# A change to a kernel

A Trainium2 kernel in Tile. Each change is traced through the code before it is run; then its result is given, and at the end why.

## The inputs

From the reference program:

~~~python
D_MODEL = 1024
BATCH = 1
SEQ = 1024
DEPTH = 1
N_META = 16
POOL_WIDTH = D_MODEL // 2
POOL_WINDOWS = (2, 4, 8, 16)
POOL_GROUP = POOL_WIDTH // len(POOL_WINDOWS)
N_HEADS = 8
HEAD_DIM = 64
ATTN_WIDTH = N_HEADS * HEAD_DIM
Q_BLOCK = 128
RMS_EPS = 1e-6
IN_SIZES = (POOL_WIDTH, POOL_WIDTH, ATTN_WIDTH, ATTN_WIDTH, ATTN_WIDTH, ATTN_WIDTH, N_HEADS, D_MODEL, D_MODEL)
N_IN = 2 * POOL_WIDTH + 4 * ATTN_WIDTH + N_HEADS + 2 * D_MODEL
kernel_name = "gated_pool_forgetting_attn_hybrid"
_drawn_inputs = setup_inputs
def setup_inputs(seed: int = 0) -> dict:
    key = jax.random.key(seed)
    ks = jax.random.split(key, 12)
    f0 = sum(IN_SIZES[:6])
    x = jax.random.normal(ks[0], (BATCH, SEQ, D_MODEL), jnp.float32)
    meta_tokens = jax.random.normal(ks[1], (N_META, D_MODEL), jnp.float32)
    norm_g = 1.0 + 0.02 * jax.random.normal(ks[2], (DEPTH, D_MODEL), jnp.float32)
    w_in = jax.random.normal(ks[3], (DEPTH, D_MODEL, N_IN), jnp.float32) * D_MODEL ** -0.5
    w_in = w_in.at[:, :, f0:f0 + N_HEADS].multiply(0.1)
    b_forget = (jnp.linspace(1.0, 6.0, N_HEADS, dtype=jnp.float32)[None, :]
                + 0.1 * jax.random.normal(ks[4], (DEPTH, N_HEADS), jnp.float32))
    pool_w = jax.random.normal(ks[5], (DEPTH, len(POOL_WINDOWS), POOL_GROUP, POOL_GROUP), jnp.float32) * POOL_GROUP ** -0.5
    pool_scale = 1.0 + 0.1 * jax.random.normal(ks[6], (DEPTH, POOL_WIDTH), jnp.float32)
    w_up_pool = jax.random.normal(ks[7], (DEPTH, POOL_WIDTH, D_MODEL), jnp.float32) * POOL_WIDTH ** -0.5
    w_up_attn = jax.random.normal(ks[8], (DEPTH, ATTN_WIDTH, D_MODEL), jnp.float32) * ATTN_WIDTH ** -0.5
    w_out = jax.random.normal(ks[9], (DEPTH, D_MODEL, D_MODEL), jnp.float32) * D_MODEL ** -0.5
    final_norm_g = 1.0 + 0.02 * jax.random.normal(ks[10], (D_MODEL,), jnp.float32)
    return {"x": x, "meta_tokens": meta_tokens, "norm_g": norm_g, "w_in": w_in,
            "b_forget": b_forget, "pool_w": pool_w, "pool_scale": pool_scale,
            "w_up_pool": w_up_pool, "w_up_attn": w_up_attn, "w_out": w_out,
            "final_norm_g": final_norm_g}
def setup_inputs(seed=0):
    import zlib
    import numpy as np
    out = dict(_drawn_inputs(seed))
    spreads = {}
    factors = {'meta_tokens': 5.035, 'norm_g': 6.331, 'final_norm_g': 2.922}
    for name, (base, spread) in spreads.items():
        noise = np.random.default_rng([zlib.crc32(name.encode()), seed]).standard_normal(out[name].shape)
        drawn = base * np.exp(spread * noise) if base else spread * noise
        out[name] = __import__('jax').numpy.asarray(drawn.astype(out[name].dtype))
    for name, factor in factors.items():
        out[name] = (out[name] * factor).astype(out[name].dtype)
    return out
~~~

## The kernel

This version passes the check below. Parts that the changes do not touch are left out, as marked.

~~~python
from contextlib import ExitStack
import concourse.bass as bass
import concourse.tile as tile
from concourse import mybir
from concourse._compat import with_exitstack
from concourse.masks import make_identity
F32 = mybir.dt.float32
F32R = mybir.dt.float32r
AF = mybir.ActivationFunctionType
ALU = mybir.AluOpType
AX = mybir.AxisListType
D = 1024
NM = 16
SEQ = 1024
L = NM + SEQ
KO = D // 128
H = 8
EPS = 1e-6
NEG = -1e30
KB = 128
NB = 9
KS = tuple(min(KB * b, L - KB) for b in range(NB))
OWN = L - KB * (NB - 1)
COL_U, COL_Z, COL_Q, COL_K, COL_V, COL_ZA = 0, 512, 1024, 1536, 2048, 2560
COL_F, COL_GP, COL_GA = 3072, 3080, 4104
PIECES = ((0, 384), (384, 768), (768, 1040))
HROW = 1088
PADS = {"lead": 32, "rest": 0}
HALVES = ((0, 512), (512, 1024))
PJ, PT = 3, 2
PACE = 1.67
LATENCY = 1800.0
LAT2 = 1600.0
LM1, LM2 = 1400.0, 3200.0
FIRST = 2200.0
NPH = 3
LAG = 2
NRC = 2
EVAC = (((0, 1),), ((0,), (1,)))
WARM = (4, 0)
def r32(ap):
    return ap.bitcast(F32)
def mm_ns(n):
    return max(n * 0.4219, 107.0)
@with_exitstack
def tile_hybrid_block(ctx, tc, x, meta, norm_g, w_in, b_forget, pool_w, pool_scale,
# ... lines 47 to 54 left out
    PS = bass.MemoryType.PSUM
    def fill_up(pool, name):
        if PADS[name]:
            pool.tile([128, PADS[name] // 4], F32, name=name, bufs=1)
    cst = ctx.enter_context(tc.tile_pool(name="cst", bufs=1))
    HX = ExitStack()
    hp = HX.enter_context(tc.tile_pool(name="hp", bufs=1, side="right"))
    fill_up(cst, "lead")
    wp = ctx.enter_context(tc.tile_pool(name="wp", bufs=2))
    gp = ctx.enter_context(tc.tile_pool(name="gp", bufs=13))
    stg = ctx.enter_context(tc.tile_pool(name="stg", bufs=2))
    sm = ctx.enter_context(tc.tile_pool(name="sm", bufs=2))
    fill_up(sm, "rest")
    A = ExitStack()
    ap_ = A.enter_context(tc.tile_pool(name="ap", bufs=1))
    at_ = A.enter_context(tc.tile_pool(name="at", bufs=1))
    dr = ctx.enter_context(tc.tile_pool(name="dr", bufs=1, space=bass.MemoryType.DRAM))
    pj = ctx.enter_context(tc.tile_pool(name="pj", bufs=PJ, space=PS))
    psT = ctx.enter_context(tc.tile_pool(name="psT", bufs=PT, space=PS))
    G_, P_ = ExitStack(), ExitStack()
    psG = G_.enter_context(tc.tile_pool(name="psG", bufs=1, space=PS))
    ctx.enter_context(tc.manual_schedule(engines={mybir.EngineType.PE}))
    ident = at_.tile([128, 128], F32, name="ident")
    make_identity(nc, ident)
    epsp = cst.tile([128, 1], F32, name="epsp")
    nc.vector.memset(epsp, -0.5)
    mask = at_.tile([KB, KB], F32, name="mask")
# ... lines 82 to 84 left out
    tail = at_.tile([KB, OWN], F32, name="tail")
# ... lines 86 to 90 left out
    own = at_.tile([KB, 1], F32, name="own")
# ... lines 92 to 94 left out
    negc = at_.tile([KB, NB, H], F32, name="negc")
    psc = cst.tile([128, 4], F32, name="psc")
    bfb = at_.tile([128, H], F32, name="bfb")
    def after(ins, prev):
        tc.add_manual_dep(ins.ins, prev.ins.name,
                          mybir.DependencyInfo(mybir.DependencyClass.NoSync, mybir.DependencyReason.DATA),
                          reason="order")
    def behind(ins, prev):
        tc.add_manual_dep(ins.ins, prev.ins.name,
                          mybir.DependencyInfo(mybir.DependencyClass.Sync, mybir.DependencyReason.DATA),
                          reason="wait")
    def rstd_of(ss):
        n = ss.shape[0]
        r = sm.tile([128, 1], F32, name="rstd", bufs=4)
        nc.gpsimd.tensor_scalar(r[:n], ss, EPS, None, op0=ALU.add)
        nc.gpsimd.tensor_tensor(r[:n], r[:n], epsp[:n], op=ALU.pow)
        return r
    hx = [[hp.tile([128, 4, HROW], F32R, name=f"{n}{j}")[:, :, :L] for n in ("hh", "hl")] for j in range(2)]
# ... lines 113 to 115 left out
    def pool_tt(out, x, y, op):
        for c in range(0, out.shape[-1], 256):
            ins = nc.gpsimd.tensor_tensor(out[:, c:c + 256], x[:, c:c + 256], y[:, c:c + 256], op=op)
        return ins
    def tt(out, x, y, op, eng):
        if eng is nc.gpsimd:
            pool_tt(out, x, y, op)
        else:
            eng.tensor_tensor(out, x, y, op=op)
    los = []
    def split_w(srcs, pool=None, tags=("wh", "wl")):
        raw = wp.tile([128, KO, 128], F32, name="raw")
# ... lines 128 to 131 left out
        hi = (pool or wp).tile([128, KO, 128], F32R, name="whi", tag=tags[0])
        lo = (pool or wp).tile([128, KO, 128], F32R, name="wlo", tag=tags[1])
# ... lines 134 to 139 left out
    def w_chunk(col, **kw):
        return split_w([w_in2[:, :, col:col + 128]], **kw)
    def g_mm3(ps, terms):
        seq = [(lh, rh) for lh, ll, rh, rl in terms] + [(lh, rl) for lh, ll, rh, rl in terms] + \
              [(ll, rh) for lh, ll, rh, rl in terms]
        n = ps.shape[-1]
        for i, (a, b) in enumerate(seq):
            nc.tensor.matmul(ps, a, b, start=(i == 0), stop=(i == len(seq) - 1))
            yield mm_ns(n)
    def g_proj(w, t0, t1):
        wh, wl = w
        ps = pj.tile([128, 512], F32, name="pj")[:, :t1 - t0]
        yield from g_mm3(ps, [(wh[:, k, :], wl[:, k, :], hh[k][:, t0:t1], hl[k][:, t0:t1]) for k in range(KO)])
        return ps
    def run(g):
        for _ in g:
            pass
    gb = [psG.tile([128, 512], F32, name=f"gb{j}") for j in range(2)]
    junk = gp.tile([128, D], F32, name="junk", tag="g")
    def norm_load(i):
        c0 = i * 128
        n = min(128, L - c0)
        xt = ap_.tile([128, D], F32, name="xt", tag="s", bufs=6)
        nc.sync.dma_start(xt[:n], meta if n < 128 else x2[c0:c0 + n, :])
        return xt
    def norm_stat(xt, n):
        ss = sm.tile([128, 1], F32, name="ss")
        nc.scalar.activation(junk[:n], xt[:n], AF.Square, scale=D ** -0.5, accum_out=ss[:n])
        return rstd_of(ss[:n])
    def norm_scale(xt, n, r):
        for j, (c0, c1) in enumerate(HALVES):
            nc.vector.scalar_tensor_tensor(xt[:n, c0:c1], xt[:n, c0:c1], r[:n], gb[j][:n],
                                           op0=ALU.mult, op1=ALU.mult)
    def norm_t(i0, xt, n, parts=(0, 1)):
        c0 = i0 * 128
        if n < 128:
            both = psT.tile([128, KO, n], F32, name="pt")
# ... lines 177 to 184 left out
        for j in parts:
            if (2 * i0 + j) % 3 == 2:
                pt = psG.tile([128, 4, 128], F32, name="pn")
            else:
                pt = psT.tile([128, 4, 128], F32, name="pt")
# ... lines 190 to 195 left out
    QA, KA, QL, V, VT, Y = {}, {}, {}, {}, {}, {}
    def rows(e):
        return slice(64 * e, 64 * e + 64), slice(64 - 64 * e, 128 - 64 * e)
    def zero_q(p):
        for e in range(2):
            nc.gpsimd.memset(r32(QL[p, e])[rows(e)[1]], 0.0)
    def alloc_q(p, zero=True):
        for e in range(2):
            QA[p, e] = gp.tile([128, SEQ], F32R, name="qa", tag="g")
            QL[p, e] = gp.tile([128, SEQ], F32R, name="ql", tag="g")
        if zero:
            zero_q(p)
    def alloc_k(p):
        for e in range(2):
            KA[p, e] = gp.tile([128, L], F32R, name="ka", tag="g")
    def keys_of(t0, t1):
        r = [(0, min(t1, SEQ) - t0, t0 + NM)]
        if t1 > SEQ:
            r.append((SEQ - t0, t1 - t0, 0))
        return [(slice(a, b), slice(d, d + b - a)) for a, b, d in r]
    def q_piece(p, w, c0, c1):
        ps = yield from g_proj(w, c0, c1)
        def hi(e, r):
            nc.scalar.activation(QA[p, e][r, c0:c1], ps[rows(e)[0]], AF.Copy, scale=0.125)
        def lo(e):
            a, _ = rows(e)
            nc.vector.scalar_tensor_tensor(QL[p, e][a, c0:c1], ps[a], 0.125, r32(QA[p, e][a, c0:c1]),
                                           op0=ALU.mult, op1=ALU.subtract)
        for group in EVAC[p > 0]:
# ... lines 225 to 228 left out
            for e in group:
                lo(e)
                if p:
                    hi(e, rows(e)[1])
    def k_piece(p, w, t0, t1):
        ps = yield from g_proj(w, t0, t1)
        for group in EVAC[p > 0]:
            for e in group:
                a, o = rows(e)
                for c, d in keys_of(t0, t1):
                    nc.scalar.activation(KA[p, e][a, d], ps[a, c], AF.Copy)
            for e in group:
                a, o = rows(e)
                for c, d in keys_of(t0, t1):
                    nc.vector.tensor_tensor(KA[p, e][o, d], ps[a, c], r32(KA[p, e][a, d]), op=ALU.subtract)
    def v_piece(p, w, t0, t1):
        ps = yield from g_proj(w, t0, t1)
        for c, d in keys_of(t0, t1):
            nc.scalar.activation(VT[p][:, d], ps[:, c], AF.Copy)
    def v_alloc(p):
        for e in range(2):
            V[p, e] = ap_.tile([KB, NB, 2, 64], F32R, name="V", bufs=3)
    def v_blocks(p, *parts):
        pt = pj.tile([128, 4, 2, 64], F32, name="pj")
# ... lines 253 to 266 left out
    def f_q(p):
        w = w_chunk(COL_Q + p * 128)
        alloc_q(p)
        for c0, c1 in HALVES:
            yield from q_piece(p, w, c0, c1)
    def f_k(p):
        w = w_chunk(COL_K + p * 128)
        alloc_k(p)
        for c0, c1 in PIECES:
            yield from k_piece(p, w, c0, c1)
    def f_v(p):
        w = w_chunk(COL_V + p * 128)
        VT[p] = gp.tile([128, L], F32, name="vt", tag="g")
        v_alloc(p)
        for c0, c1 in PIECES:
            yield from v_piece(p, w, c0, c1)
            if c0:
                yield from v_blocks(p, {384: (1, 3), 768: (3, 6)}[c0])
    spill, stores, evacs = {}, [], []
    def f_raw(key, col):
        w = w_chunk(col)
        dt = dr.tile([128, SEQ], F32, name=f"sp_{key[0]}{key[1]}")
        spill[key] = dt
        for c0, c1 in HALVES:
            ps = yield from g_proj(w, c0, c1)
            st = stg.tile([128, 512], F32, name="st")
            evacs.append(nc.scalar.activation(st, ps, AF.Copy))
            stores.append(nc.sync.dma_start(dt[:, c0:c1], st))
    def f_u(g):
        w = w_chunk(COL_U + g * 128)
        dt = dr.tile([128, L], F32, name=f"sp_u{g}")
        spill["u", g] = dt
        for c0, c1 in PIECES:
            ps = yield from g_proj(w, c0, c1)
            st = stg.tile([128, 512], F32, name="st")[:, :c1 - c0]
            nc.scalar.activation(st, ps, AF.Copy)
            for c, d in keys_of(c0, c1):
                last = nc.sync.dma_start(dt[:, d], st[:, c])
            stores.append(last)
    class Fill:
        def __init__(self):
            self.must, self.free, self.debt, self.now, self.cur, self.last = [], [], 0.0, 0, None, None
        def add(self, name, g, gate=0, apart=False):
            self.must.append((name, g, gate, apart))
        def add_free(self, g):
            self.free.append(("free", g, 0, False))
        def _step(self):
# ... lines 314 to 323 left out
            except StopIteration:
                self.last, self.cur = self.cur[0], None
                return 0.0
        def pull(self, ns):
            self.debt += ns
            while self.debt > 0:
                c = self._step()
                if c is None:
                    self.debt = 0.0
                    return
                self.debt -= c
        def until(self, *names):
            while any(m[0] in names for m in self.must) or (self.cur is not None and self.cur[0] in names):
                assert self._step() is not None
            self.debt = min(self.debt, 0.0)
        def drain(self):
            while self._step() is not None:
                pass
    F = Fill()
    SM = ExitStack()
    SM.enter_context(tc.manual_schedule())
    onesr = ap_.tile([128, 128], F32R, name="onesr", tag="neg", bufs=2)
    nc.vector.memset(r32(onesr), 1.0)
    grow = gp.tile([1, D], F32, name="grow", tag="g")
# ... lines 348 to 350 left out
    warm = psG.tile([128, 4, 128], F32, name="pn")
    def warm_up(n):
        for _ in range(n):
            nc.tensor.matmul(warm, onesr, onesr[:, None, :].to_broadcast([128, 4, 128]), start=True, stop=True)
# ... lines 355 to 358 left out
    def load_raw(col, pool=None, tag="raw", parts=1):
        raw = (pool or wp).tile([128, KO, 128], F32, name="raw", tag=tag)
        for k in range(0, KO, KO // parts):
            nc.sync.dma_start(raw[:, k:k + KO // parts], w_in2[:, k:k + KO // parts, col:col + 128])
        return raw
    def split_hi(raw, pool, tag):
        hi = pool.tile([128, KO, 128], F32R, name="whi", tag=tag)
        nc.scalar.activation(hi, raw, AF.Copy)
        return hi
    def split_lo(raw, hi, pool, tag):
        lo = pool.tile([128, KO, 128], F32R, name="wlo", tag=tag)
        nc.gpsimd.tensor_tensor(lo, raw, r32(hi), op=ALU.subtract)
        return hi, lo
# ... lines 372 to 377 left out
    def ntok(i):
        return min(128, L - 128 * i)
# ... lines 380 to 383 left out
    wq = [wp.tile([128, KO, 128], F32R, name=n, tag=t) for n, t in (("whi", "wh"), ("wlo", "wl"))]
# ... lines 385 to 397 left out
    for t0, t1 in ((0, 256), (256, 512), (512, 768), (768, L)):
        todo += [("q", t0, min(t1, SEQ)), ("k", t0, t1), ("v", t0, t1)]
    for n, (kind, t0, t1) in enumerate(todo):
# ... lines 401 to 412 left out
        if n == 0:
            hv_ = split_hi(rv, gp, "g")
            wv = split_lo(rv, hv_, gp, "g")
            VT[0] = gp.tile([128, L], F32, name="vt", tag="g")
# ... lines 417 to 422 left out
        if n == 4:
            wf = at_.tile([128, KO, H], F32, name="wf", bufs=1)
            nc.sync.dma_start(wf, w_in2[:, :, COL_F:COL_F + H])
        if n == 8:
            wfs = at_.tile([128, KO, 2 * H], F32R, name="wfs", bufs=1)
# ... lines 428 to 432 left out
    psS = P_.enter_context(tc.tile_pool(name="psS", bufs=2, space=PS, reuse_waits="tile"))
    psO = P_.enter_context(tc.tile_pool(name="psO", bufs=1, space=PS, reuse_waits="tile"))
# ... lines 435 to 437 left out
    def gates():
        fT = gp.tile([16, L], F32, name="fT", tag="g")
        tri = gp.tile([KB, 2, KB], F32, name="tri", tag="g")
# ... lines 441 to 443 left out
        for t0, t1 in PIECES:
            ps = pj.tile([128, 512], F32, name="pj")
# ... lines 446 to 451 left out
        pt = psT.tile([128, 512], F32, name="pt")
        for b in range(NB):
            nc.tensor.transpose(pt[:, b * 16:(b + 1) * 16], fT[:, KS[b]:KS[b] + KB], ident[:16, :16])
        fz = sm.tile([KB, 384], F32, name="fz", bufs=1)
        z, lf, u, d, one = [fz[:, n * NB * H:(n + 1) * NB * H].rearrange("p (b h) -> p b h", h=H) for n in range(5)]
        car = at_.tile([KB, NB, H], F32, name="car", bufs=1)
# ... lines 458 to 475 left out
        nc.vector.tensor_scalar(lf[:, NB - 1, :], lf[:, NB - 1, :], own, None, op0=ALU.mult)
        F.pull(8 * LATENCY)
        pc = psT.tile([128, 512], F32, name="pt")
        lff = lf.rearrange("p b h -> p (b h)")
# ... lines 480 to 484 left out
        nc.vector.tensor_tensor(negc, car, pc[:KB, :NB * H].rearrange("p (b h) -> p b h", h=H), op=ALU.add)
        F.pull(LATENCY)
    pw = wp.tile([128, KO, 128], F32, name="raw")[:, :4]
    nc.sync.dma_start(pw, pool_w[0].rearrange("g c d -> c g d"))
    pwh = sm.tile([128, 4, 128], F32R, name="pwh", bufs=1)
    pwl = sm.tile([128, 4, 128], F32R, name="pwl", bufs=1)
    exps, dves = [], []
    sums = dr.tile([16, 128, 16], F32, name="sums")
    recs = dr.tile([256, 32], F32, name="recs")
    for p in range(4):
        for n in ("y", "y2"):
            spill[n, p] = dr.tile([128, SEQ], F32, name=f"sp_{n}{p}")
    TD = {n: dr.tile([512, 512], F32, name=f"td{n}") for n in (1, 2, 3, 4, 5)}
    WB = {"11": w_out[0][:512, :512], "12": w_out[0][:512, 512:], "21": w_out[0][512:, :512], "22": w_out[0][512:, 512:]}
    GS = {n: dr.tile([512, 768], F32, name=f"gs{n}") for n in (1, 2, 3, 4, 5)}
    GB = {f"{r + 1}{c + 1}": (w_in[0][512 * r:512 * r + 512, z:z + 512], w_in[0][512 * r:512 * r + 512, g:g + 256])
          for r in range(2) for c, (z, g) in enumerate(((COL_ZA, COL_GA + 512), (COL_Z, COL_GA + 768)))}
    for j in range(4, 8):
        spill["ga", j] = dr.tile([128, SEQ], F32, name=f"sp_ga{j}")
    HS = {n: dr.tile([512, 512], F32, name=f"hs{n}") for n in ("11", "22", "l11", "l22", "A", "B", "C", "X")}
    accs = []
    def hblock(d, blk):
        r, c = int(blk[0]) - 1, int(blk[1]) - 1
        return r32(d[c][:, :, 512 * r:512 * r + 512])
    def rows_of(t):
        return t.rearrange("(k p) c -> p k c", p=128)
    def put(dst, src):
        after(nc.sync.dma_start(dst, src), stores[-1])
    def put_g(dst, src):
        put(dst[:, :512], src[0])
        put(dst[:, 512:], src[1])
    def add(dst, src):
        d, r = [t.rearrange("r c -> (r c)").rearrange("(p m) -> p m", m=2048) for t in (dst, src)]
        behind(nc.gpsimd.dma_start(d, r, accum_op=ALU.add, max_dma_last_dim=8192), trs[-1])
    trs = []
    def put_h(n):
        put(rows_of(HS[n]), hblock(hh4, n))
        put(rows_of(HS["l" + n]), hblock(hl4, n))
    def put_neg(blk, k, *dsts):
        t = ap_.tile([128, 512], F32, name="neg", bufs=2)
        after(nc.scalar.activation(t, hblock(hh4, blk)[:, k], AF.Copy, scale=-1.0), exps[-1])
        for c in range(0, 512, 256):
            sub = nc.gpsimd.tensor_tensor(t[:, c:c + 256], t[:, c:c + 256], hblock(hl4, blk)[:, k, c:c + 256],
                                          op=ALU.subtract)
            after(sub, accs[-1])
        for d in dsts:
            put(HS[d][128 * k:128 * k + 128], t)
    def n21(k):
        put_neg("21", k, "X", "A")
    def n12(k):
        put_neg("12", k, "C")
    def add_y(p):
        d, r = [spill[n, p].rearrange("(p k) c -> p (k c)", k=2) for n in ("y", "y2")]
        behind(nc.gpsimd.dma_start(d, r, accum_op=ALU.add, max_dma_last_dim=8192), trs[-1])
    SUMS = {
# ... lines 540 to 555 left out
    def sums_of(i):
        for fn, *args in SUMS.get(i, []):
            fn(*args)
    GSRC = [GB["11"], GB["21"], GS[2], GS[1], GB["22"], GS[3], GS[4]]
    def gsrc(n, q):
        if n in (2, 3, 5, 6):
            return GSRC[n][:, {"a": 0, "b": 256, "g": 512}[q]:][:, :256]
        return GSRC[n][1] if q == "g" else GSRC[n][0][:, 256 * (q == "b"):][:, :256]
    HSRC = [None, None, HS["B"], HS["A"], HS["C"], HS["X"], HS["22"]]
    class Unit:
        def __init__(self, p, e, half):
            self.p, self.e, self.half = p, e, half
            self.q0 = 512 * half
            self.t0 = NM + self.q0
            self.nb = 5 if half == 0 else NB
            self.kb = [KB] * self.nb
            self.c0 = [max(0, b * KB - self.t0) for b in range(self.nb)]
            self.S, self.P = [], {}
        def a_steps(self):
            for b in range(self.nb):
                w = 512 - self.c0[b]
                yield w, 1.04 * w + 70, 2 * mm_ns(w), (lambda b=b: self.qk(b))
        def c_steps(self):
            for b in range(self.nb):
                w = 512 - self.c0[b]
                yield w, 1.75 * w + 130, 2 * mm_ns(w), (lambda b=b: self.soft(b))
        def qk(self, b):
            p, e, q0, t0, kb, c0 = self.p, self.e, self.q0, self.t0, self.kb[b], self.c0[b]
            h = 2 * p + e
            ka, qa, ql = KA[p, e], QA[p, e], QL[p, e]
            d1 = max(0, min(512, b * KB + KB - t0))
            own_keys = b == NB - 1
            if b == 0:
                self.m = psT.tile([KB, 512], F32, name="pt")
            m = self.m
            if b % 2 == 0:
                self.st = ap_.tile([KB, 2, 512], F32, name="S", tag="s", bufs=6)
            s = self.st[:, b % 2, :]
            self.S.append(s)
            ps = psS.tile([128, 512], F32, name="ps")
            k0 = KS[b]
            nc.tensor.matmul(ps[:kb, c0:], ka[:, k0:k0 + kb], qa[:, q0 + c0:q0 + 512], start=True, stop=False)
            nc.tensor.matmul(ps[:kb, c0:], ka[:, k0:k0 + kb], ql[:, q0 + c0:q0 + 512], start=False, stop=True)
            nb_ = negc[:kb, b, h:h + 1]
            f0 = max(d1, c0)
            if d1 > c0:
                j = t0 + c0 - b * KB
                mk = tail if own_keys else mask[:, j:j + d1 - c0]
                nc.vector.scalar_tensor_tensor(s[:kb, c0:d1], ps[:kb, c0:d1], nb_, mk, op0=ALU.add, op1=ALU.add)
            if f0 < 512:
                nc.scalar.activation(s[:kb, f0:], ps[:kb, f0:], AF.Identity, bias=nb_)
            S0 = self.S[0]
            if b == 0:
                nc.scalar.activation(m, S0, AF.Copy)
            else:
                nc.vector.tensor_tensor(m[:kb, c0:], m[:kb, c0:], s[:kb, c0:], op=ALU.max)
        def maxes(self, extra=0.0, hook=None):
            F.pull(LM1 + extra)
            mt = ap_.tile([KB, 512], F32, name="mt")
            tr = nc.vector.transpose(mt, self.m)
            if hook is not None:
                hook(tr)
            r, r2 = self.m[:, :16], self.m[:, 16:32]
            x, y, mx = [sm.tile([128, 16], F32, name=n) for n in ("mx", "my", "mz")]
# ... lines 620 to 626 left out
            self.pm = psT.tile([128, 512], F32, name="pt")
            nc.vector.transpose(self.pm, mx[:, :, None].to_broadcast([128, 16, 32]))
            F.pull(LM2)
        def soft(self, b):
            kb, c0 = self.kb[b], self.c0[b]
            s = self.S[b]
            if b == 0:
                self.po = psO.tile([128, 512], F32, name="po")
                self.acc = ap_.tile([KB, 512], F32, name="acc", bufs=2)
            nc.vector.tensor_tensor(s[:kb, c0:], s[:kb, c0:], self.pm[:kb, c0:], op=ALU.subtract)
            exps.append(nc.scalar.activation(s[:kb, c0:], s[:kb, c0:], AF.Exp))
            ph = ap_.tile([128, 512], F32R, name="ph", bufs=NPH)
            pl = ap_.tile([128, 512], F32R, name="pl", bufs=NPH)
            nc.scalar.activation(ph[:kb, c0:], s[:kb, c0:], AF.Copy)
            dves.append(nc.vector.tensor_tensor(pl[:kb, c0:], s[:kb, c0:], r32(ph[:kb, c0:]), op=ALU.subtract))
            self.P[b] = (ph, pl)
            acc, S0 = self.acc, self.S[0]
            if b == 1:
                if c0:
                    nc.gpsimd.tensor_copy(acc[:, :c0], S0[:, :c0])
                accs.append(nc.gpsimd.tensor_tensor(acc[:, c0:], S0[:, c0:], s[:, c0:], op=ALU.add))
            elif b > 1:
                accs.append(nc.gpsimd.tensor_tensor(acc[:kb, c0:], acc[:kb, c0:], s[:kb, c0:], op=ALU.add))
            if b >= LAG:
                self.av(b - LAG)
        def av(self, b):
            kb, c0 = self.kb[b], self.c0[b]
            v = V[self.p, self.e][:kb, b].rearrange("p j d -> p (j d)")
            for i, r in enumerate(self.P.pop(b)):
                nc.tensor.matmul(self.po[:, c0:], v, r[:kb, c0:], start=(b == 0 and i == 0),
                                 stop=(b == self.nb - 1 and i == 1))
        def finish(self):
            hr, lr = rows(self.e)
            po, acc = self.po, self.acc
            t = ap_.tile([128, 512], F32, name="t")
            if self.p == 3:
# ... lines 663 to 666 left out
            for n, part in (("y", hr), ("y2", lr))[:1 if self.p == 3 else 2]:
                nc.sync.dma_start(spill[n, self.p][hr, self.q0:self.q0 + 512], t[part])
            at = ap_.tile([KB, 512], F32, name="mt")
            after(nc.vector.transpose(at, acc), dves[-1])
            r = sm.tile([128, 16], F32, name="sr")
            nc.vector.tensor_reduce(r, at.rearrange("p (j b) -> p j b", b=32), axis=AX.X, op=ALU.add)
            nc.sync.dma_start(sums[4 * self.p + 2 * self.e + self.half], r)
    def merged(a, c):
        out_ = []
        for lst in (a, c):
            tot = sum(s[0] for s in lst) or 1
            acc = 0.0
            for s in lst:
                out_.append(((acc + 0.5 * s[0]) / tot, s))
                acc += s[0]
        for _, (w, dve, pe, f) in sorted(out_, key=lambda t: t[0]):
            f()
            F.pull(max(0.0, PACE * dve - pe))
    cols = {"gp": COL_GP, "ga": COL_GA, "za": COL_ZA, "zp": COL_Z}
    raws = [(n, j) for n, c in (("gp", 8), ("ga", 4)) for j in range(c)]
    for g in (3, 2, 1, 0):
# ... lines 688 to 690 left out
    def pair_fill(p):
        if p < 4:
            F.add(f"q{p}", f_q(p))
            F.add(f"k{p}", f_k(p))
            F.add(f"v{p}", f_v(p), 4 * p - 2)
            F.add(f"v{p}", v_blocks(p, (6, 9), (0, 1)), 4 * p - 2, apart=True)
# ... lines 697 to 699 left out
    def sums_at(i, tr):
        trs.append(tr)
        sums_of(i)
        if i % 4 == 1 and i > 1:
            add_y(i // 4 - 1)
    units = [Unit(p, e, half) for p in range(4) for e in range(2) for half in range(2)]
    merged(list(units[0].a_steps()), [])
    units[0].maxes(FIRST)
    for i, u in enumerate(units):
        nxt = units[i + 1] if i + 1 < 16 else None
        F.now = i
# ... lines 711 to 713 left out
        for b in range(u.nb - LAG, u.nb):
            F.pull(LATENCY)
            u.av(b)
        if i == 1:
            after(nc.scalar.activation(pwh, pw, AF.Copy), exps[-1])
            nc.gpsimd.tensor_tensor(pwl, pw, r32(pwh), op=ALU.subtract)
        if nxt is not None:
            nxt.maxes(hook=lambda tr: sums_at(i, tr))
        u.finish()
        if i == 13:
            g_raw0 = [gp.tile([128, 2, 512], F32, name="graw", tag="g") for _ in range(2)]
            for k in range(2):
                put(g_raw0[k], rows_of(GSRC[0][0])[:, 2 * k:2 * k + 2])
        if i == 14:
            g_w0 = [[gp.tile([128, 2, 512], F32R, name="gw0", tag="g") for _ in range(2)] for _ in range(2)]
            for k in range(2):
                after(nc.scalar.activation(g_w0[0][k], g_raw0[k], AF.Copy), exps[-1])
                for c in range(0, 2):
                    for h0 in (0, 256):
                        after(nc.gpsimd.tensor_tensor(g_w0[1][k][:, c, h0:h0 + 256], g_raw0[k][:, c, h0:h0 + 256],
                                                      r32(g_w0[0][k][:, c, h0:h0 + 256]), op=ALU.subtract), accs[-1])
        if nxt is not None and nxt.p != u.p:
            F.until(f"v{nxt.p}")
            pair_fill(nxt.p + 1)
    F.drain()
    last_dve = dves[-1]
    A.close()
    P_.close()
    bp = ctx.enter_context(tc.tile_pool(name="bp", bufs=1, reuse_waits="tile"))
    p8 = ctx.enter_context(tc.tile_pool(name="p8", bufs=3, space=PS, reuse_waits="tile"))
    def btile(name, dt=F32, tag="b"):
        return bp.tile([128, SEQ], dt, name=name, tag=tag, bufs=8)
    def bank():
        cnt[0] += 1
        return (pj if cnt[0] % 2 else p8).tile([128, 512], F32, name="pj")
    cnt = [0]
    ypl = {}
    def pool_mm(g):
        yh = hq.tile([128, SEQ], F32R, name="yh", tag="w")
        yl = hq.tile([128, SEQ], F32R, name="yl", tag="w")
        plh, pll = chains[g][1:]
        for c0, c1 in HALVES:
            ps = p8.tile([128, 512], F32, name="pj")
# ... lines 757 to 765 left out
    def attn_in(p):
        y = gp.tile([128, SEQ], F32, name="y", tag="g")
        nc.sync.dma_start(y, spill["y", p])
        Y[p] = y
    RC = {}
    def rc_in(p):
        RC[p] = rc = gp.tile([128, SEQ], F32, name="rc", tag="g")
        for e in range(2):
            rw = recs.rearrange("(h c) r -> h (c r)", h=H)[4 * e + p:4 * e + p + 1]
            nc.sync.dma_start(rc[rows(e)[0]], rw.to_broadcast([64, SEQ]))
    def attn_norm(p):
        nc.vector.tensor_tensor(Y[p], Y[p], RC[p], op=ALU.mult)
    def attn_out(p):
        nc.vector.tensor_tensor(Y[p], Y[p], za[p], op=ALU.mult)
        yh = hq.tile([128, SEQ], F32R, name="yah", tag="h")
        yl = hq.tile([128, SEQ], F32R, name="yal", tag="h")
        nc.scalar.activation(yh, Y[p], AF.Copy)
        nc.vector.tensor_tensor(yl, Y[p], r32(yh), op=ALU.subtract)
        ya.append((yh, yl))
    def pool_chain(g):
        u = U[g]
        win = 2 << g
        s, lo = u, 0
        step = 1
        bufs2 = [gp.tile([128, L], F32, name="s2", tag="g") for _ in range(2 if g else 1)]
        i = 0
        while step < win:
            n = bufs2[i % len(bufs2)]
            add = nc.vector.tensor_tensor(n[:, lo + step:], s[:, lo + step:], s[:, lo:L - step], op=ALU.add)
            if g == 3 and not i:
                after(add, last_dve)
            s, lo = n, lo + step
            step *= 2
            i += 1
            yield
        nc.vector.scalar_tensor_tensor(u[:, NM:], s[:, NM:], 1.0 / win, u[:, NM:], op0=ALU.mult, op1=ALU.subtract)
        chains[g] = [u]
        yield
    def pool_split(g):
        u = chains[g][0]
        plh, pll = [gp.tile([128, SEQ], F32R, name=n, tag="g") for n in ("plh", "pll")]
        nc.scalar.activation(plh, u[:, NM:], AF.Copy)
        nc.vector.tensor_tensor(pll, u[:, NM:], r32(plh), op=ALU.subtract)
        chains[g] += [plh, pll]
    fin = sm.tile([128, 384], F32, name="fin", tag="fz", bufs=1)
# ... lines 811 to 813 left out
    def sums_in():
        for p in range(4):
            nc.sync.dma_start(lall[32 * p:32 * p + 32],
                              sums[4 * p:4 * p + 4].rearrange("u (a r) j -> r u a j", r=32))
    def sums_out():
        nc.vector.tensor_reduce(rall.rearrange("p (u j) -> p u j", u=4), lall.rearrange("p u a j -> p u j a"),
                                axis=AX.X, op=ALU.add)
        nc.vector.reciprocal(rall, rall)
        nc.vector.transpose(fin[:, 320:], rall)
        nc.sync.dma_start(recs.rearrange("(b p) r -> p b r", p=128), rect)
    chains, ya, zp, za = {}, [], {}, {}
    raw_h, op_h, op_w, raw_w = {}, {}, {}, {}
    for n in range(2):
        op_h[n] = [[d[n][:, 2 * k:2 * k + 2, :512] for k in range(2)] for d in (hh4, hl4)]
    def pair_in(n, q):
        raw_w[n, q] = wp.tile([128, 4, 256], F32, name="graw", tag="raw")
        nc.sync.dma_start(raw_w[n, q], rows_of(gsrc(n, q)))
    def h_in(n):
        raw_h[n] = [wp.tile([128, 2, 512], F32, name="hraw", tag=t) for t in ("wh", "wl")]
        for k in range(2):
            nc.sync.dma_start(raw_h[n][k], rows_of(HSRC[n])[:, 2 * k:2 * k + 2])
    def w_split(e):
        n, i = e
        raw = raw_w[n, "aabbgg"[i]][:, :, 128 * (i % 2):][:, :, :128]
        op = bp.tile([128, 2, 4, 128], F32R, name="gw", tag="y", bufs=6)
        op_w[e] = op
        nc.scalar.activation(op[:, 0], raw, AF.Copy)
        if splits[0] % 3 == 2:
            nc.vector.tensor_tensor(op[:, 1], raw, r32(op[:, 0]), op=ALU.subtract)
        else:
            for k in (0, 2):
                nc.gpsimd.tensor_tensor(op[:, 1, k:k + 2], raw[:, k:k + 2], r32(op[:, 0, k:k + 2]), op=ALU.subtract)
        splits[0] += 1
    splits = [0]
    def h_split(n):
        op_h[n] = [[hq.tile([128, 2, 512], F32R, name="gh", tag="h") for _ in range(2)] for _ in range(2)]
        hi, lo = op_h[n]
        for k in range(2):
            nc.scalar.activation(hi[k], raw_h[n][k], AF.Copy, scale=-1.0 if n == 2 else 1.0)
        for k in range(2):
            if n == 2:
                nc.vector.scalar_tensor_tensor(lo[k], raw_h[n][k], -1.0, r32(hi[k]), op0=ALU.mult, op1=ALU.subtract)
            else:
                nc.vector.tensor_tensor(lo[k], raw_h[n][k], r32(hi[k]), op=ALU.subtract)
    def stat(n, i, p, k):
        if n == 0 and i < 4:
            return g_w0[p][k // 2][:, k % 2, i * 128:(i + 1) * 128]
        return op_w[n, i][:, p, k]
    ga_ = [pool.tile([128, 512], F32, name=n) for pool, n in ((pj, "pj"), (pj, "pj"), (pj, "pj"), (psT, "pt"))]
    gb_ = [pool.tile([128, 512], F32, name=n) for pool, n in ((p8, "pj"), (p8, "pj"), (p8, "pj"), (psT, "pt"))]
    T0_, T1_ = slice(0, 512), slice(512, 1024)
# ... lines 865 to 880 left out
    def keep(dst, ps):
        evacs.append(nc.scalar.activation(dst, ps, AF.Copy))
    def silu(z, ps, scale=1.0):
        evacs.append(nc.scalar.activation(z, ps, AF.Silu, scale=scale))
    def plus_(dst, ps, a=None):
        return nc.vector.tensor_tensor(dst, ps, dst if a is None else a, op=ALU.add)
    later = []
    def g_store(j, half, src):
        later.append((spill["ga", j][:, half], src))
    def g_flush():
        while later:
            nc.sync.dma_start(*later.pop(0))
    def stage():
        return stg.tile([128, 512], F32, name="st")
    def evict(e):
        n, i = e
        ps = onto[e]
        if i < 4:
# ... lines 899 to 910 left out
            elif n == 5:
                plus_(zp[i][:, T1_], ps)
                silu(zp[i][:, T1_], zp[i][:, T1_], -1.0)
            else:
                silu(za[i][:, T1_], ps)
            return
        x, r = [t[:, i - 4] for t in XE]
        if n == 0:
            keep(x, ps)
        elif n in (1, 6):
            st = stage()
            plus_(st, ps, x)
            g_store(i, T0_ if n == 1 else T1_, st)
        elif n == 2:
            plus_(x, ps)
        elif n == 3:
            keep(r, ps)
        elif n == 4:
            st = stage()
            plus_(st, ps, x)
            plus_(st, r)
            g_store(i + 2, T0_, st)
        else:
            plus_(x, ps)
            plus_(r, x)
            g_store(i + 2, T1_, r)
    for i in range(4):
        za[i], zp[i] = btile("za"), btile("zp")
    XE = [bp.tile([128, 2, 512], F32, name=n, tag="xe", bufs=2) for n in ("gx", "ge")]
    U = {}
    def u_in(g):
        U[g] = gp.tile([128, L], F32, name="u", tag="g")
        nc.sync.dma_start(U[g], spill["u", g])
    pairs = [(0, "g")] + [(n, q) for n in range(1, 7) for q in {5: "bag", 6: "gba"}.get(n, "abg")]
    pair_in(*pairs.pop(0))
    u_in(3)
    pair_in(*pairs.pop(0))
    h_in(2)
    u_in(2)
    run(pool_chain(3))
    M2 = ExitStack()
    M2.enter_context(tc.manual_schedule())
    sums_in()
    halves = {}
    def split_next(e):
        w_split(e)
        q = e[0], "aabbgg"[e[1]]
        halves[q] = halves.get(q, 0) + 1
        if halves[q] == 2 and pairs:
            pair_in(*pairs.pop(0))
    c0_ = pool_chain(0)
    def open_hq():
        nonlocal hq
        HX.close()
        hq = ctx.enter_context(tc.tile_pool(name="hq", bufs=8, side="right", reuse_waits="tile"))
    def pad_hq():
        hq.tile([128, SEQ], F32, name="wpad", tag="w")
        hq.tile([128, SEQ], F32, name="pad", bufs=1)
    def steps_of(g):
        return lambda: next(g, None)
    c2_, c1_ = pool_chain(2), pool_chain(1)
    hq = None
    before = {
        (1, 3): [open_hq, lambda: h_split(2), lambda: h_in(4), lambda: pad_hq()],
    }
    extra = {
        (0, 0): [lambda: u_in(1), lambda: u_in(0), lambda: h_in(3), sums_out],
        (0, 1): [steps_of(c2_)],
        (0, 2): [steps_of(c2_), steps_of(c2_)],
        (0, 3): [steps_of(c2_)],
        (0, 4): [steps_of(c1_)],
        (0, 5): [steps_of(c1_), steps_of(c1_)],
        (1, 0): [steps_of(c0_), lambda: attn_in(0)],
        (1, 1): [steps_of(c0_), lambda: attn_in(1), lambda: rc_in(0)],
        (1, 4): [lambda: h_split(3), lambda: h_in(5)],
        (1, 5): [lambda: rc_in(1), lambda: attn_in(2)],
        (2, 0): [lambda: attn_in(3)],
        (2, 2): [lambda: attn_norm(0)],
        (2, 4): [lambda: attn_norm(1)],
        (2, 5): [lambda: rc_in(2), lambda: rc_in(3)],
        (3, 1): [lambda: h_split(4), lambda: h_in(6)],
        (3, 3): [lambda: pool_split(3)],
        (3, 4): [lambda: attn_norm(2)],
        (3, 5): [lambda: pool_split(2)],
        (4, 1): [lambda: h_split(5)],
        (4, 3): [lambda: attn_norm(3)],
        (4, 5): [lambda: pool_split(1)],
        (5, 3): [lambda: h_split(6)],
        (5, 1): [lambda: pool_split(0)],
        (5, 0): [lambda: silu(za[0][:, T0_], za[0][:, T0_]), lambda: silu(za[1][:, T0_], za[1][:, T0_])],
        (5, 4): [lambda: silu(za[2][:, T0_], za[2][:, T0_]), lambda: silu(za[3][:, T0_], za[3][:, T0_])],
    }
    AH = 4
# ... lines 1004 to 1022 left out
    def up_weights(j, a):
        raw = wp.tile([128, 4, 128], F32, name="rawu", tag="raw")
        nc.sync.dma_start(raw, (wup_p, wup_a)[a][:, :, j * 128:(j + 1) * 128])
        wh = wp.tile([128, 4, 128], F32R, name="whu", tag="wh")
        wl = wp.tile([128, 4, 128], F32R, name="wlu", tag="wl")
        last = nc.scalar.activation(wh, raw, AF.Copy)
        nc.vector.tensor_tensor(wl, raw, r32(wh), op=ALU.subtract)
        return wh, wl, last
    def gate_row(j, a):
        t = btile("rl")
        nc.sync.dma_start(t, spill[("gp", "ga")[a], j])
        return t
    def up(j, a, ws, sg_, prev=None):
# ... lines 1036 to 1041 left out
        if a:
            G[j] = gp.tile([128, SEQ], F32, name="G", tag="g")
# ... lines 1044 to 1064 left out
    W = {}
    T_ = (slice(0, 512), slice(512, 1024))
    WSRC = [WB["11"], WB["21"], TD[2], TD[1], TD[3], WB["22"], TD[4]]
    def w_load(n, h):
        tag, bufs = ("xe", 2) if (2 * n + h) % 8 > 5 else ("y", 6)
        W[n, h] = bp.tile([128, 2, 512], F32, name="W", tag=tag, bufs=bufs)
        return nc.sync.dma_start(W[n, h], WSRC[n].rearrange("(k p) c -> p k c", p=128)[:, 2 * h:2 * h + 2])
    def wk(n, k):
        return W[n, k // 2][:, k % 2, :]
    def operand(tag):
        return [[hq.tile([128, 2, 512], F32R, name="op" + tag, tag=tag) for _ in range(2)] for _ in range(2)]
    def pick(op_, k, n):
        return op_[n][k // 2][:, k % 2, :]
    def split_op(op_, k, src, neg=False):
        h_ = pick(op_, k, 0)
        if neg:
            nc.scalar.activation(h_, src, AF.Copy, scale=-1.0)
            return nc.vector.scalar_tensor_tensor(pick(op_, k, 1), src, -1.0, r32(h_), op0=ALU.mult, op1=ALU.subtract)
        nc.scalar.activation(h_, src, AF.Copy)
        return nc.vector.tensor_tensor(pick(op_, k, 1), src, r32(h_), op=ALU.subtract)
    X3 = [gp.tile([128, 2, 512], F32, name="X3", tag="g") for _ in range(2)]
    def side(d, k, blk):
        r, c = {"11": (0, 0), "12": (0, 1), "21": (1, 0), "22": (1, 1)}[blk]
        return d[k + 4 * c][:, T_[r]]
    def s_first(k):
        tt(X3[k // 2][:, k % 2, :], side(G, k, "11"), side(G, k, "21"), ALU.subtract, nc.gpsimd)
    def s_second(k):
        tt(side(G, k, "21"), side(G, k, "22"), side(G, k, "21"), ALU.subtract, nc.vector)
        tt(side(G, k, "11"), side(G, k, "21"), side(G, k, "11"), ALU.add, nc.vector)
    def s_third(k, prev):
        for c in range(0, 512, 256):
            g12, g11 = [side(G, k, b)[:, c:c + 256] for b in ("12", "11")]
            behind(nc.gpsimd.tensor_tensor(g12, g11, g12, op=ALU.subtract), prev)
# ... lines 1098 to 1125 left out
    fgb = gp.tile([128, D], F32, name="fgb", tag="g")
# ... lines 1127 to 1131 left out
    bk = [pool.tile([128, 512], F32, name=n) for pool, n in
# ... lines 1133 to 1135 left out
    def prod(ps, A_, B_, i, start, c0=0, c1=512):
        n = 0
        for p, q in ((0, 0), (0, 1), (1, 0)):
            for k in range(4):
                nc.tensor.matmul(ps, pick(A_, k, p)[:, i * 128:(i + 1) * 128], pick(B_, k, q)[:, c0:c1],
                                 start=start and n == 0, stop=n == 11, skip_group_check=True)
                n += 1
    def plus(r, c0, ps):
        part = xr[r][:, c0:c0 + ps.shape[-1]]
        if c0 < 512:
            return part, nc.vector.tensor_tensor(part, ps, part, op=ALU.add)
        return part, nc.vector.tensor_tensor(part, part, ps, op=ALU.subtract)
    def gain(r, c0, c1, eng):
        tt(xr[r][:, c0:c1], xr[r][:, c0:c1], fgb[:, c0:c1], ALU.mult, eng)
    def arrive(r, c0, ps):
        part, add = plus(r, c0, ps)
        if r not in cnts:
            sss[r] = sm.tile([128, 4], F32, name="sso", bufs=8)
            tots[r] = sm.tile([128, 1], F32, name="sst", bufs=8)
# ... lines 1155 to 1157 left out
        sq = stg.tile([128, 512], F32, name="sq", tag="st")
# ... lines 1159 to 1165 left out
    def store(r, c):
        o, t = wp.tile([128, D], F32, name="o", tag=("wh", "wl")[r % 2]), tots[r]
        rr = slice(r * 128, (r + 1) * 128)
        nc.gpsimd.tensor_tensor(t, t, epsp, op=ALU.pow)
        (a0, a1), (b0, b1) = HALVES[c], HALVES[1 - c]
        after(nc.vector.scalar_tensor_tensor(o[:, a0:a1], xr[r][:, a0:a1], t, fgb[:, a0:a1],
                                             op0=ALU.mult, op1=ALU.mult), marks[-1][0])
        nc.sync.dma_start(o2[rr, a0:a1], o[:, a0:a1])
        after(nc.scalar.activation(o[:, b0:b1], xr[r][:, b0:b1], AF.Copy, scale=t), marks[-1][1])
        nc.scalar.dma_start(o2[rr, b0:b1], o[:, b0:b1])
    srcs = ["11", "12", "11", "21", None, "12", "22"]
    ops, lows = {0: (opA, opB)}, {}
    def prep(n):
        A_, B_ = operand("wh"[n % 2]), operand("wh"[n % 2])
# ... lines 1180 to 1224 left out
_INS = ['x', 'meta_tokens', 'norm_g', 'w_in', 'b_forget', 'pool_w', 'pool_scale',
        'w_up_pool', 'w_up_attn', 'w_out', 'final_norm_g']
_OUTS = [((1, 1024, 1024), 'float32')]
def kernel(**inputs):
# ... lines 1229 to 1235 left out
    for name in _INS:
        a = _np.ascontiguousarray(inputs[name])
        arrays[f"in_{name}_dram"] = a
        args.append(nc.dram_tensor(f"in_{name}_dram", a.shape, _mybir.dt.from_np(a.dtype), kind="ExternalInput").ap())
    for i, (shape, dtype) in enumerate(_OUTS):
        dt = _mybir.dt.from_np(_np.dtype(dtype))
        args.append(nc.dram_tensor(f"out_{i}_dram", shape, dt, kind="ExternalOutput").ap())
# ... lines 1243 to 1248 left out
~~~

## The check

Each version is built for the chip and then run in the instruction-level simulator with its race detector on. The run must end, and the outputs must be finite and agree with the reference within bounds. A version can fail by a data race, a semaphore race, a deadlock, NaN or inf, wrong values, a read of memory that it has not written, or a refusal by the build. The simulator fills memory that was never written with NaN and refuses most reads of bytes that still belong to an earlier tile. Tile gives a tile its slot at its first write; tiles of one tag take their slots in the order in which the code first writes them, while other ready work may be reordered; a deadlock over slots is found when the kernel is built.

## Change 1, to the kernel above

~~~diff
--- before.py
+++ after.py
@@ -28,10 +28,11 @@
 PADS = {"lead": 32, "rest": 0}
 HALVES = ((0, 512), (512, 1024))
 PJ, PT = 3, 2
-PACE = 1.67
+PACE = 1.0
 LATENCY = 1800.0
 LAT2 = 1600.0
-LM1, LM2 = 1400.0, 3200.0
+LM1, LM2 = 1400.0, 1800.0
+TAIL = 900.0
 FIRST = 2200.0
 NPH = 3
 LAG = 2
@@ -489,7 +490,8 @@
     pwh = sm.tile([128, 4, 128], F32R, name="pwh", bufs=1)
     pwl = sm.tile([128, 4, 128], F32R, name="pwl", bufs=1)
     exps, dves = [], []
-    sums = dr.tile([16, 128, 16], F32, name="sums")
+    sums = dr.tile([128, 16, 16], F32, name="sums")
+    accd = dr.tile([128, 16, 512], F32, name="accd")
     recs = dr.tile([256, 32], F32, name="recs")
     for p in range(4):
         for n in ("y", "y2"):
@@ -574,11 +576,11 @@
         def a_steps(self):
             for b in range(self.nb):
                 w = 512 - self.c0[b]
-                yield w, 1.04 * w + 70, 2 * mm_ns(w), (lambda b=b: self.qk(b))
+                yield w, 1.05 * w + 165 + 300 * (b * KB + KB > self.t0), 2 * mm_ns(w), (lambda b=b: self.qk(b))
         def c_steps(self):
             for b in range(self.nb):
                 w = 512 - self.c0[b]
-                yield w, 1.75 * w + 130, 2 * mm_ns(w), (lambda b=b: self.soft(b))
+                yield w, 2.6 * w + 376, 2 * mm_ns(w), (lambda b=b: self.soft(b))
         def qk(self, b):
             p, e, q0, t0, kb, c0 = self.p, self.e, self.q0, self.t0, self.kb[b], self.c0[b]
             h = 2 * p + e
@@ -666,11 +668,7 @@
                 nc.scalar.activation(t, po, AF.Copy)
             for n, part in (("y", hr), ("y2", lr))[:1 if self.p == 3 else 2]:
                 nc.sync.dma_start(spill[n, self.p][hr, self.q0:self.q0 + 512], t[part])
-            at = ap_.tile([KB, 512], F32, name="mt")
-            after(nc.vector.transpose(at, acc), dves[-1])
-            r = sm.tile([128, 16], F32, name="sr")
-            nc.vector.tensor_reduce(r, at.rearrange("p (j b) -> p j b", b=32), axis=AX.X, op=ALU.add)
-            nc.sync.dma_start(sums[4 * self.p + 2 * self.e + self.half], r)
+            nc.sync.dma_start(accd[:, 4 * self.p + 2 * self.e + self.half], acc)
     def merged(a, c):
         out_ = []
         for lst in (a, c):
@@ -712,7 +710,7 @@
             F.until(f"q{nxt.p}", f"k{nxt.p}")
         merged(list(nxt.a_steps()) if nxt else [], list(u.c_steps()))
         for b in range(u.nb - LAG, u.nb):
-            F.pull(LATENCY)
+            F.pull(TAIL)
             u.av(b)
         if i == 1:
             after(nc.scalar.activation(pwh, pw, AF.Copy), exps[-1])
@@ -811,10 +809,22 @@
     lall = fin[:, :256].rearrange("p (u a j) -> p u a j", u=4, a=4)
     rall = fin[:, 256:320]
     rect = fin[:, 320:].rearrange("p (b r) -> p b r", b=2)
+    def acc_in(k):
+        nc.sync.dma_start(zp[k % 2].rearrange("p (u c) -> p u c", u=2), accd[:, 2 * k:2 * k + 2])
+    def acc_sum(k):
+        at = zp[2 + k % 2]
+        sall = XE[1][:, 0, :256].rearrange("p (u j) -> p u j", j=16)
+        nc.vector.transpose(at, zp[k % 2])
+        nc.vector.tensor_reduce(sall[:, 2 * k:2 * k + 2].rearrange("p u j -> p (u j)"),
+                                at.rearrange("p (j b) -> p j b", b=32), axis=AX.X, op=ALU.add)
+        if k + 2 < 8:
+            acc_in(k + 2)
+        if k == 7:
+            nc.sync.dma_start(sums, sall)
     def sums_in():
         for p in range(4):
             nc.sync.dma_start(lall[32 * p:32 * p + 32],
-                              sums[4 * p:4 * p + 4].rearrange("u (a r) j -> r u a j", r=32))
+                              sums[:, 4 * p:4 * p + 4].rearrange("(a r) u j -> r u a j", r=32))
     def sums_out():
         nc.vector.tensor_reduce(rall.rearrange("p (u j) -> p u j", u=4), lall.rearrange("p u a j -> p u j a"),
                                 axis=AX.X, op=ALU.add)
@@ -944,13 +954,14 @@
     pairs = [(0, "g")] + [(n, q) for n in range(1, 7) for q in {5: "bag", 6: "gba"}.get(n, "abg")]
     pair_in(*pairs.pop(0))
     u_in(3)
+    acc_in(0)
+    acc_in(1)
     pair_in(*pairs.pop(0))
     h_in(2)
     u_in(2)
     run(pool_chain(3))
     M2 = ExitStack()
     M2.enter_context(tc.manual_schedule())
-    sums_in()
     halves = {}
     def split_next(e):
         w_split(e)
@@ -974,31 +985,33 @@
         (1, 3): [open_hq, lambda: h_split(2), lambda: h_in(4), lambda: pad_hq()],
     }
     extra = {
-        (0, 0): [lambda: u_in(1), lambda: u_in(0), lambda: h_in(3), sums_out],
-        (0, 1): [steps_of(c2_)],
-        (0, 2): [steps_of(c2_), steps_of(c2_)],
-        (0, 3): [steps_of(c2_)],
-        (0, 4): [steps_of(c1_)],
-        (0, 5): [steps_of(c1_), steps_of(c1_)],
-        (1, 0): [steps_of(c0_), lambda: attn_in(0)],
-        (1, 1): [steps_of(c0_), lambda: attn_in(1), lambda: rc_in(0)],
-        (1, 4): [lambda: h_split(3), lambda: h_in(5)],
-        (1, 5): [lambda: rc_in(1), lambda: attn_in(2)],
-        (2, 0): [lambda: attn_in(3)],
-        (2, 2): [lambda: attn_norm(0)],
-        (2, 4): [lambda: attn_norm(1)],
-        (2, 5): [lambda: rc_in(2), lambda: rc_in(3)],
+        (0, 0): [lambda: acc_sum(0), lambda: u_in(1), steps_of(c2_)],
+        (0, 1): [lambda: acc_sum(1), lambda: u_in(0), steps_of(c2_)],
+        (0, 2): [lambda: acc_sum(2), lambda: h_in(3), steps_of(c2_)],
+        (0, 3): [lambda: acc_sum(3), steps_of(c2_)],
+        (0, 4): [lambda: acc_sum(4), steps_of(c1_)],
+        (0, 5): [lambda: acc_sum(5), steps_of(c1_)],
+        (1, 0): [lambda: acc_sum(6), steps_of(c1_)],
+        (1, 1): [lambda: acc_sum(7), lambda: attn_in(0)],
+        (1, 2): [lambda: attn_in(1)],
+        (1, 4): [lambda: h_split(3), lambda: h_in(5), sums_in],
+        (1, 5): [lambda: attn_in(2)],
+        (2, 0): [sums_out, steps_of(c0_), lambda: attn_in(3)],
+        (2, 1): [steps_of(c0_)],
+        (2, 3): [lambda: rc_in(0), lambda: rc_in(1)],
+        (3, 0): [lambda: attn_norm(0)],
         (3, 1): [lambda: h_split(4), lambda: h_in(6)],
-        (3, 3): [lambda: pool_split(3)],
-        (3, 4): [lambda: attn_norm(2)],
+        (3, 2): [lambda: attn_norm(1)],
+        (3, 3): [lambda: pool_split(3), lambda: rc_in(2), lambda: rc_in(3)],
         (3, 5): [lambda: pool_split(2)],
         (4, 1): [lambda: h_split(5)],
-        (4, 3): [lambda: attn_norm(3)],
+        (4, 3): [lambda: attn_norm(2)],
         (4, 5): [lambda: pool_split(1)],
         (5, 3): [lambda: h_split(6)],
         (5, 1): [lambda: pool_split(0)],
         (5, 0): [lambda: silu(za[0][:, T0_], za[0][:, T0_]), lambda: silu(za[1][:, T0_], za[1][:, T0_])],
-        (5, 4): [lambda: silu(za[2][:, T0_], za[2][:, T0_]), lambda: silu(za[3][:, T0_], za[3][:, T0_])],
+        (5, 4): [lambda: silu(za[2][:, T0_], za[2][:, T0_]), lambda: silu(za[3][:, T0_], za[3][:, T0_]),
+                 lambda: attn_norm(3)],
     }
     AH = 4
     for e in order[4:AH]:
~~~

### Trace

1. The diff, hunk by hunk.
 - Constants: `PACE` 1.67 to 1.0, `LM2` 3200 to 1800, new `TAIL`. These feed `F.pull` only.
 - DRAM: `sums` becomes [128, 16, 16]; new `accd` is [128, 16, 512].
 - `a_steps`, `c_steps`: new cost numbers for `merged`.
 - `finish`: the per-unit transpose and reduce (tags "mt", "sr") go; `acc` is stored to `accd`.
 - Tail loop: `F.pull(TAIL)`.
 - New `acc_in`, `acc_sum` use `zp[0..3]` (bp tag "b", 8 slots) and `XE[1]` (tag "xe"). `sums_in` is re-indexed.
 - `acc_in(0)`, `acc_in(1)` come before M2; `sums_in()` leaves its place just after `M2.enter_context(tc.manual_schedule())`.
 - `extra` is rewritten. It moves first writes and last reads of gp tag "g" (13 slots): `u`, `s2`, `y`, `rc`, `plh`, `pll`.

2. Pacing. A wide step of `a_steps` used to pull about 1.67 * 602 = 1005 ns less the matmul time; now it is 703, plus 300 on the diagonal. A wide step of `c_steps` goes from 1.67 * 1026 = 1713 to 1707. `LM2` and `TAIL` shrink, so fewer filler steps run early. Can a consumer then precede its producer? `F.until(f"q{nxt.p}", f"k{nxt.p}")` and `F.until(f"v{nxt.p}")` still force the projections, and `F.drain()` runs the rest. `_step` is partly left out. Spills pass through tracked DRAM tiles, so a later store only delays its reader.

3. `finish`. Is all of `acc` written before `nc.sync.dma_start(accd[:, ...], acc)`? For half 0, t0 = 16, so at b = 1 c0 = 112: `tensor_copy(acc[:, :c0], S0[:, :c0])` covers 0..111 and the add covers 112..511. For half 1, t0 = 528 and c0 = 0 at b = 1. Every column is written. The index 4p + 2e + half runs 0..15, within 16. `acc` has two slots, so unit i + 2 waits for the DMA of unit i; this is a tracked release.

4. `acc_sum` arithmetic. `acc_in(k)` puts units 2k and 2k+1 side by side in 1024 columns. `nc.vector.transpose(at, zp[k % 2])` works on 32×32 blocks (as the Trainium skill's VectorE page says), giving at[32a+r, 32j+b] = in[32a+b, 32j+r]. The reduce over b gives [128, 32], and the output `sall[:, 2k:2k+2]` viewed "p (u j)" is 32 contiguous values. For k = 0 they are columns 0..31, for k = 3 96..127, for k = 7 224..255. All 256 are written before `nc.sync.dma_start(sums, sall)`. SBUF fp32 on VectorE is legal.

5. `sums_in`. `sums[:, 4p:4p+4].rearrange("(a r) u j -> r u a j", r=32)` is [32, 4, 4, 16], the shape of `lall[32p:32p+32]`. The old layout delivered the same element sum[u, 32a+r, j] to the same place. It runs at (1, 4), after the store at (1, 1); `sums_out` follows at (2, 0) and `rc_in` at (2, 3) or later. The producers precede the reads.

6. Scratch reuse. `acc_in(k + 2)` rewrites `zp[k % 2]` after the transpose that read it, so write-after-read is tracked. `XE[1]` is `r`, whose first printed evict write is `n == 3`; the `sums` store is at (1, 1). Does evict write `zp` for n = 0 or 1? Those lines of `evict` are left out. The printed part writes `zp[i][:, T1_]` at n = 5. This stays open and is not decided here.

7. Do the pool chains still complete? `pool_chain(2)` has win 8: three adds and a final, four steps at (0,0) to (0,3). `pool_chain(1)` has three, at (0,4), (0,5), (1,0). `pool_chain(0)` has two, at (2,0) and (2,1). Each count matches the yields, and each ends before its `pool_split`.

8. Tag "g" has `bufs=13`. Does the new order of allocation and release still fit? First the early part. `g_w0` holds 4 through (0,3); `u` 3, 2, 1, 0 makes 8; two `s2` of chain 2 make 10. By (2,0) `g_w0` is free after its last `stat(n == 0, i < 4)`. Then u 4, y 4, one `s2`: 9. After (2,1) that `s2` is free: 8. At (2,3) rc0 and rc1: 10. After `attn_norm(0)` at (3,0) and `attn_norm(1)` at (3,2): 8. The count fits so far.

9. The later part, new order.
 - (3,3): `pool_split(3)` adds plh and pll: 10; u3 is released after pll: 9. Then rc2 and rc3: 11.
 - (3,5): `pool_split(2)`: 13, then u2 released: 12, namely u0, u1, y 4, pl 4, rc2, rc3.
 - (4,3): `attn_norm(2)` releases rc2: 11.
 - (4,5): `pool_split(1)`: 13, then u1 released: 12, namely u0, y 4, pl 6, rc3.
 - (5,1): `pool_split(0)` needs two more: 14 against 13 slots.
 The `plh` write takes the thirteenth slot; the `pll` write finds none.

10. The same count on the old order, as a check. rc2 and rc3 came at (2,5), `attn_norm(2)` at (3,4), `attn_norm(3)` at (4,3). After (4,5) live are u0, y 4, pl 6 = 11; (5,1) makes exactly 13. The old order fits with no slot to spare; the new one holds rc3 longer.

11. What could release a slot for `pll` of group 0? u0 is read by that very instruction: `tensor_tensor(pll, u[:, NM:], r32(plh), ...)`. rc3 is released by `attn_norm(3)`, now in the list of (5, 4). The `order` list is left out; in plain order (5, 4) comes after (5, 1). Both `pll` and `attn_norm(3)` are `nc.vector` instructions under `M2.enter_context(tc.manual_schedule())`, which keeps the written order, so the release stands behind the waiter on one queue. The Trainium skill calls the VectorE queue strict FIFO.

12. Could y or pl go earlier? `Y[p]` is last read in `attn_out`, which multiplies by `za[p]`, whose T1 half is written in the final evict branch after n = 5 by `silu(za[i][:, T1_], ps)`. The plh/pll pairs feed `pool_mm`, partly left out; its call is not in `extra`, and `zp[i][:, T1_]` gets its final silu only at n = 5. For groups 0 and 1 that evict is around (5,0) and (5,1) themselves. A call of `pool_mm(2)` or `pool_mm(3)` in an unprinted line before (5,1) is the one escape, and nothing printed points to it.

13. Weighing. The sums, shapes and DRAM dependences of the new reduction close. The open points are the hidden evict lines for `zp` and the pacing. The slot count does not close: 14 live tiles of tag "g" in 13 slots at (5,1), with the only nearby release queued behind the waiter on VectorE. The cycle does not depend on timing and would be met at build, before any value is compared. The forecast is a deadlock over slots.

Verdict before the run: it deadlocks (chance of passing: 6 in 100).

### Result

The version deadlocked.

~~~text
DeadlockException: Deadlock detected!
Tile pll_6001 (needed by I-6003, InstTensorTensor from kernel.py::806) is waiting for a slot of tag 'g' of pool 'gp' (bufs=13); all of that tag's slots are held by plh_5756, plh_5801, plh_5931, plh_6000, pll_5757, pll_5802, pll_5932, rc_5763, u_5299, y_5436, y_5454, y_5546, y_5572.
Tile pj_6085 (needed by I-6086, InstMatmult from kernel.py::148) is waiting for a slot of tag 'pj' (without tag= or offset=, a tile's tag is its name) of pool 'p8' (bufs=3); all of that tag's slots are held by pj_5192, pj_5193, pj_5194.
If the tiles on a line above must be live at the same time, raise bufs= for their tag or give some of them another tag.
  line 1256, in kernel: with _tile.TileContext(nc) as tc:
~~~

## Trying a fix

Steps 9 to 11 found it: `pll_6001` is the low half in `pool_split(0)`; `rc_5763` is `RC[3]`, held until `attn_norm(3)` at (5, 4). That call must precede (5, 1) on VectorE. The `pj_6085` wait in `p8` is likely a consequence.

~~~diff
--- before.py
+++ after.py
@@ -1007,10 +1007,9 @@
         (4, 1): [lambda: h_split(5)],
         (4, 3): [lambda: attn_norm(2)],
-        (4, 5): [lambda: pool_split(1)],
+        (4, 5): [lambda: attn_norm(3), lambda: pool_split(1)],
         (5, 3): [lambda: h_split(6)],
         (5, 1): [lambda: pool_split(0)],
         (5, 0): [lambda: silu(za[0][:, T0_], za[0][:, T0_]), lambda: silu(za[1][:, T0_], za[1][:, T0_])],
-        (5, 4): [lambda: silu(za[2][:, T0_], za[2][:, T0_]), lambda: silu(za[3][:, T0_], za[3][:, T0_]),
-                 lambda: attn_norm(3)],
+        (5, 4): [lambda: silu(za[2][:, T0_], za[2][:, T0_]), lambda: silu(za[3][:, T0_], za[3][:, T0_])],
     }
     AH = 4
~~~

With `attn_norm(3)` ahead of `pool_split(1)`, tag 'g' goes from 11 to 10, up to 12, then to 11 once `u` of group 1 is released. `pool_split(0)` reaches exactly 13 of 13, as the passing version did. `rc_in(3)` at (3, 3) still comes earlier. The remaining risk is the use of `zp` as scratch up to (1, 1): a left-out line of `evict` may write it at n = 0 or 1, and the deadlock would have hidden wrong values. Chance of passing: 76 in 100.

The patched version was refused by the build.

~~~text
ValueError: Unable to balance aps with more than 3 dims for APs fin_5187 and sums_766 with shapes [32, 16, 1, 16] and [32, 4, 4, 16]; aps [[384, 32], [16, 16], [1, 1], [1, 16]] and [[256, 32], [16, 4], [8192, 4], [1, 16]]
  Generated at kernel.py:826
  line 1255, in kernel: with _tile.TileContext(nc) as tc:
~~~

### A second try, on top of the first

The first fault is gone: no slot wait is reported, and another refusal that it hid now shows. `fin_5187` and `sums_766` are the two sides of the DMA in `sums_in`. The new `sums` has row stride 256 and unit stride 16, so the source order r, u, a, j has steps 256, 16, 8192, 1. Neither u with a nor a with j is one run, which leaves four dimensions. The old layout had u step 2048 and a step 512, and 4 * 512 = 2048 merged them. Step 5 compared only shapes. A repair can put u beside j: in order r, a, u, j the last two form 64 adjacent elements and three dimensions remain. `lall` must be laid out in the same order, and `sums_out` must read it so. The other new DMAs merge to two dimensions.

~~~diff
--- before.py
+++ after.py
@@ -807,5 +807,5 @@
         chains[g] += [plh, pll]
     fin = sm.tile([128, 384], F32, name="fin", tag="fz", bufs=1)
-    lall = fin[:, :256].rearrange("p (u a j) -> p u a j", u=4, a=4)
+    lall = fin[:, :256].rearrange("p (a u j) -> p a u j", u=4, a=4)
     rall = fin[:, 256:320]
     rect = fin[:, 320:].rearrange("p (b r) -> p b r", b=2)
@@ -825,7 +825,7 @@
         for p in range(4):
             nc.sync.dma_start(lall[32 * p:32 * p + 32],
-                              sums[:, 4 * p:4 * p + 4].rearrange("(a r) u j -> r u a j", r=32))
+                              sums[:, 4 * p:4 * p + 4].rearrange("(a r) u j -> r a u j", r=32))
     def sums_out():
-        nc.vector.tensor_reduce(rall.rearrange("p (u j) -> p u j", u=4), lall.rearrange("p u a j -> p u j a"),
+        nc.vector.tensor_reduce(rall.rearrange("p (u j) -> p u j", u=4), lall.rearrange("p a u j -> p u j a"),
                                 axis=AX.X, op=ALU.add)
         nc.vector.reciprocal(rall, rall)
~~~

The source becomes [32, 4, 64] with steps 256, 8192, 1, and the destination rows are 256 contiguous values, so three dimensions suffice. The reduce still sums over a for each u and j, now with steps 16, 1, 64, and writes `rall` as before. No tile, slot or byte is added. The risk left is the unprinted part of `evict`: a write to `zp` before (1, 1) would be overwritten by `acc_sum` and give wrong values. Chance of passing: 80 in 100.

The patched version passed the check.

The pass bears out both causes: `attn_norm(3)` at (4, 5) frees the slot, and the order a, u, j satisfies the DMA build. The patch cures both faults and gives up only the later place of `attn_norm(3)`; not run on a chip. The first try changed no line of pool `p8`, and the wait of `pj_6085` went away with that of `pll_6001`, so it was a consequence. "Step 5 compared only shapes" is false: step 5 also compared the elements delivered.

## Why change 1 failed

The first rule is Tile's: when all slots of its tag are held, a first write waits until one of those tiles is released, so that release must not stand behind the waiting write on one ordered engine. Before the change, `attn_norm(3)` at (4, 3) protected `pool_split(0)`.

The second rule comes from the build's refusal: a DMA's two access patterns, once their runs are merged, may need no more than three dimensions. The old `sums`, with the unit outermost, kept it.

On a chip. The build stops while the instructions are being ordered, so no program exists and nothing reaches a chip.

The trace in hindsight. The forecast of a deadlock over slots was right. Steps 9 and 11 decided it.

Step 1 is wrong in one detail: the four `pool_split` entries stand at the same keys before and after the change, so the diff does not move plh and pll. The count of step 9 does not rest on it.

Step 5 was right about shapes and elements but did not count the dimensions that the DMA needs. Step 13 then took the new reduction as closed, and the build refused it once the deadlock was gone.

Step 12 left open a `pool_mm` call in an unprinted line; the six plh/pll of the earlier groups still held show that no such release came. Step 11 rested on the unprinted `order` list, and the patched version does not test that reading, since it releases `RC[3]` already at (4, 5). Step 6's doubt about hidden `zp` writes in `evict` did not show as a fault: the patched version keeps that scratch use, and its values agree with the reference. The message's second line, pool `p8`, was not foreseen.

To carry over. When a change moves the load or the last read of a tile whose tag has few or no spare slots, recount the live tiles at each later allocation, and check that the needed release does not stand behind the waiting write on the same ordered engine. When it also changes a DRAM layout, work out the steps of both sides of each DMA and count the dimensions left after merging, not only the shapes.
